# A change to a kernel

A Trainium2 kernel in raw Bass. Each change is traced through the code before it is run; then its result is given, and at the end why.

## The inputs

From the reference program:

~~~python
D_MODEL = 1024
BATCH = 1
SEQ = 1024
DEPTH = 2
DEC_BATCH = 1
DEC_SEQ = 64
PAST_LEN = 1024
CHUNK = 64
D_MIX = D_MODEL
A_WIDTH = D_MIX // 2
A_BLOCKS = 8
A_BLOCK_W = A_WIDTH // A_BLOCKS
CONV_W = 4
LRU_C = 8.0
B_HEAD_DIM = 64
B_WIDTH = D_MIX // 4
B_HEADS = B_WIDTH // B_HEAD_DIM
IDX_HEADS = 8
IDX_DIM = 32
TOPK_MAX = 256
C_HALF = 32
C_HEAD_DIM = 2 * C_HALF
C_WIDTH = D_MIX // 4
C_HEADS = C_WIDTH // C_HEAD_DIM
Q_BLOCK = 128
EPS = 1e-6
IN_SIZES = (A_WIDTH, A_WIDTH, B_WIDTH, B_WIDTH, B_WIDTH, B_WIDTH, IDX_HEADS * IDX_DIM, IDX_DIM, IDX_HEADS,
            C_WIDTH, C_WIDTH, C_WIDTH, C_WIDTH)
D_IN = sum(IN_SIZES)
kernel_name = 'hybrid_rglru_dsa_diffattn_stream_step'
~~~

The reference program's inputs, by name, type and shape:

~~~text
x_prompt: float32 [1, 1024, 1024]
x_sample: float32 [1, 64, 1024]
cache_a_conv: float32 [2, 1, 3, 512]
state_a_h: float32 [2, 1, 512]
cache_b_k: float32 [2, 1, 1024, 4, 64]
cache_b_v: float32 [2, 1, 1024, 4, 64]
cache_b_kidx: float32 [2, 1, 1024, 32]
cache_c_k: float32 [2, 1, 1024, 4, 64]
cache_c_v: float32 [2, 1, 1024, 4, 64]
norm_pre: float32 [2, 1024]
norm_post: float32 [2, 1024]
w_in: float32 [2, 1024, 3368]
w_out: float32 [2, 1024, 1024]
a_conv_w: float32 [2, 4, 512]
a_conv_b: float32 [2, 512]
a_rg_w: float32 [2, 8, 64, 64]
a_rg_b: float32 [2, 512]
a_in_w: float32 [2, 8, 64, 64]
a_in_b: float32 [2, 512]
a_lambda: float32 [2, 512]
c_lam_q1: float32 [2, 32]
c_lam_k1: float32 [2, 32]
c_lam_q2: float32 [2, 32]
c_lam_k2: float32 [2, 32]
c_subln: float32 [2, 64]
~~~

## The kernel

This version passes the check below. Parts that the changes do not touch are left out, as marked.

~~~python
import concourse.bass as bass
from concourse import mybir
from contextlib import ExitStack
DEPTH = 2
P = 128
DM = 1024
KT = DM // P
NPR, NSA = 1024, 64
N = NPR + NSA
NT = 9
SAMPLE = NT - 1
PAST = 1024
AW = 512
AJ = AW // P
TAPS = 4
AXW = (TAPS - 1) + NPR + (TAPS - 1) + NSA
ACW = AXW - (TAPS - 1)
AS0 = NPR + TAPS - 1
HB, DB = 4, 64
HC, DC = 4, 64
CHALF = 32
HI, DI = 8, 32
TOPK = 256
EPS = 1e-6
LRU_C = 8.0
BW = 256
UW = 256
BANK = 512
LOWEST = -3.4028234663852886e38
MASKED = -1e30
UNITS = ["iq", "ik", "ax0", "ax1", "ag0", "ag1", "ck", "cq", "bk", "bq", "bv", "bg", "cv", "cg"]
RING = 2
C_CONVW, C_CONVB, C_RB, C_IB, C_LAM, C_BUF, C_H0 = 0, 16, 20, 24, 28, 32, 44
C_GPRE, C_INIT, C_LAMV, C_SUB = 48, 56, 58, 58 + 4 * CHALF
C_N = C_SUB + DC
def rows(t):
    return P if t < SAMPLE else NSA
def width(t):
    return P * (t + 1) if t < SAMPLE else PAST + NSA
def pieces(w):
    return [(c, min(BANK, w - c)) for c in range(0, w, BANK)]
def even_pieces(w):
    n = -(-w // BANK)
    assert w % (2 * n) == 0 or w == PAST + NSA
    return [(c, BANK * i, min(-(-w // n) + -(-w // n) % 2, w - c)) for i, c in
            enumerate(range(0, w, -(-w // n) + -(-w // n) % 2))]
SCORED = [t for t in range(NT) if width(t) > TOPK]
SC0, _at = {}, 0
for _t in SCORED:
    SC0[_t] = _at
    _at += width(_t)
SCW = _at
IXW = SCW // 2 + N
ORDER = [0, 1, 2, SAMPLE, 3, 4, 5, 6, 7]
BITS = 31
SPLITS = [8, 8, BITS - 16]
def schedule():
    units = [(t, kind, h) for t in ORDER for kind in "CB" for h in range(4)]
    steps = []
    per = 8
    waiting = []
    def qk(i):
        return [("qk", i, m) for m in range(2 if units[i][1] == "C" else 1)]
    steps += qk(0)
    for i, (t, kind, h) in enumerate(units):
        nk = -(-width(t) // P)
        groups = [("tr", i, g) for g in range(-(-nk // 4))]
        nxt = qk(i + 1) if i + 1 < len(units) else []
        if nxt:
            steps.append(nxt.pop(0))
        if i:
            steps.append(("pv", i - 1))
        while groups or nxt:
            if groups:
                steps.append(groups.pop(0))
            if nxt:
                steps.append(nxt.pop(0))
        if i % per == 1 and i >= per:
            steps.append(("ytr", i // per - 1))
            waiting.append(i // per - 1)
        if i > per * (ORDER.index(SAMPLE) + 1) + 2 and i % per in (3, 5, 7) and waiting:
            steps.append(("proj", waiting.pop(0)))
    steps.append(("pv", len(units) - 1))
    steps.append(("ytr", NT - 1))
    for n in waiting + [NT - 1]:
        steps.append(("proj", n))
    return units, steps
ATT, STEPS = schedule()
SLOTJOBS = [("xt", t) for t in range(NT)] + [("fm", "iq", 0), ("fm", "iq", 1), ("fm", "ik", 0), ("iwt",), ("iw",)]
for _t in SCORED:
    SLOTJOBS += [("iqs", _t, 0), ("iqs", _t, 1)] if _t == SCORED[0] else []
    for _h in range(HI):
        SLOTJOBS.append(("ix", _t, _h))
        if _h in (3, 5) and _t != SCORED[-1]:
            SLOTJOBS.append(("iqs", SCORED[SCORED.index(_t) + 1], _h // 4))
SLOTJOBS += [("fm", u, s) for u in UNITS[2:6] for s in range(2)]
SLOTJOBS += [("ga", j, g) for j in range(AJ) for g in range(2)]
SLOTJOBS += [("fm", u, s) for u in UNITS[6:10] for s in range(2)]
TMG = [(0, 4), (4, 8), (8, 9)]
SLOTJOBS += [("tm", u, g) for u in UNITS[10:] for g in range(len(TMG))]
SLOTJOBS += [s for s in STEPS if s[0] in ("qk", "proj")]
SLOT = {k: n for n, k in enumerate(SLOTJOBS)}
UNIT_END = {u: ("fm", u, 1) for u in UNITS[:10]} | {u: ("tm", u, 2) for u in UNITS[10:]} | {"ik": ("iwt",)}
MAPS = [s for s in STEPS if s[0] == "qk"]
TJOB = {k: n for n, k in enumerate([s for s in STEPS if s[0] in ("tr", "ytr")])}
def groups_of(i):
    return -(-(-(-width(ATT[i][0]) // P)) // 4)
def build(nc, x0, w_in, acst, gate_w, npost, w_out, ckT, kidxT, vcache,
          y, o_k, o_ik, o_v, o_conv, o_h):
    f32, bf16, i32, u16 = mybir.dt.float32, mybir.dt.bfloat16, mybir.dt.int32, mybir.dt.uint16
    ALU = mybir.AluOpType
    ACT = mybir.ActivationFunctionType
    X = mybir.AxisListType.X
    ctx = ExitStack()
    with ctx:
        f32r = mybir.dt.float32r
        room = [nc.sbuf_base]
        def region(name, cols):
            at = (room[0] + 31) // 32 * 32
            room[0] = at + 4 * cols
            return nc.alloc_sbuf_tensor_at(name, [P, cols], f32, offset=at), at
        def rounded(name, cols, at):
            return nc.alloc_sbuf_tensor_at(name, [P, cols], f32r, offset=at)
        def sb(name, cols, dt=f32):
            at = (room[0] + 31) // 32 * 32
            room[0] = at + cols * (2 if dt == bf16 else 4)
            return nc.alloc_sbuf_tensor_at(name, [P, cols], dt, offset=at)
# ... lines 128 to 135 left out
        r_res, at_res = region("r_res", DM)
        gpost = sb("gpost", DM)
# ... lines 138 to 151 left out
        wo = r_xn[:, 0:KT * DM].rearrange("p (k n) -> p k n", k=KT)
        qk = r_qk[:, :].rearrange("p (c n) -> p c n", c=8)
# ... lines 154 to 164 left out
        yTb = r_ax[:, 0:4 * N].rearrange("p (c n) -> p c n", c=4)
        ag = r_ag[:, :].rearrange("p (j n) -> p j n", j=AJ)
# ... lines 167 to 176 left out
        qpb = r_sc[:, 4 * N:4 * N + 4 * P].rearrange("p (h c n) -> p h c n", h=2, c=2)
        ixh = r_ix[:, :].bitcast(bf16)
        unsel = {t: ixh[:, SC0[t]:SC0[t] + width(t)] for t in SCORED}
        eqs = ixh[:, SCW:SCW + N]
        eqn = r_ix[:, :].bitcast(u16)[:, SCW + N:SCW + 2 * N]
        sc = {t: r_sc[:, SC0[t]:SC0[t] + width(t)] for t in SCORED}
        ex = [r_sc[:, b * N:(b + 1) * N] for b in range(4)]
        ring = [r_w[:, b * KT * UW:(b + 1) * KT * UW].rearrange("p (k n) -> p k n", k=KT) for b in range(RING)]
        pT = [r_w[:, b * NT * P:(b + 1) * NT * P].rearrange("p (k n) -> p k n", k=NT) for b in range(2)]
        yt = [r_w[:, 2 * NT * P + b * 512:2 * NT * P + (b + 1) * 512] for b in range(2)]
        ysq = r_w[:, 2 * NT * P + 1024:2 * NT * P + 1024 + DC]
        mixsq = r_w[:, :].bitcast(bf16)[:, 2 * (2 * NT * P + 1024 + DC):2 * (2 * NT * P + 1024 + DC) + DM]
        wg = r_res[:, :].rearrange("p (j g n) -> p j g n", j=AJ, g=2)
        res = r_res
        ssx, rsx = sm[:, 0:NT], sm[:, 16:16 + NT]
        iw = sm[:, 32:32 + NT * HI].rearrange("p (t h) -> p t h", t=NT)
        cnt, need = sm[:, 104:111], sm[:, 112:119]
        bitf = sm[:, 120:121]
        sp4, nsp8 = sm[:, 124:128], sm[:, 220:224]
        spt = sm[:, 128:144].rearrange("p (a j) -> p a j", a=4)
        lams = sm[:, 144:148]
        nlam = sm[:, 148:149]
        negm = sm[:, 152:156]
        den = sm[:, 156:160]
        rden = sm[:, 160:164]
        mixc = sm[:, 164:166]
        msc, rsc = sm[:, 168:172], sm[:, 172:176]
        sso, rso = sm[:, 176:178], sm[:, 178:180]
        hl = sm[:, 184:192].rearrange("p (j g) -> p j g", j=AJ)
        cvl = sm[:, 192:216].rearrange("p (j g c) -> p j g c", j=AJ, g=2)
        lamp = sm[:, 216:217]
        v, smask, cb, kb = smi[:, 0:7], smi[:, 7:14], smi[:, 14:21], smi[:, 21:28]
        bitv = smi[:, 28:29]
        lamjunk = sb("lamjunk", CHALF)
        sub2 = sb("sub2", DC)
        ps = ctx.enter_context(nc.psum_tensor("ps", [P, 8 * BANK], f32))
        slot_ap = [ps[:, 0:3 * BANK], ps[:, 3 * BANK:6 * BANK]]
        tbank = ps[:, 6 * BANK:7 * BANK]
        obank = ps[:, 7 * BANK:7 * BANK + DC]
        SEMS = []
        def sem(name):
            s = ctx.enter_context(nc.semaphore(name))
            SEMS.append(s)
            return s
        filled = [sem("filled_a"), sem("filled_b")]
        drained = [sem("drained_a"), sem("drained_b")]
        t_filled, t_drained = sem("t_filled"), sem("t_drained")
        o_filled, o_drained = sem("o_filled"), sem("o_drained")
        x_in = [sem("x_in0"), sem("x_in1")]
        cst_in, wg_zero, wg_in = sem("cst_in"), sem("wg_zero"), sem("wg_in")
        w_ready = [sem("w_ready0"), sem("w_ready1")]
        ikc_in = sem("ikc_in")
        ss_ready, rs_ready, xs_ready = sem("ss_ready"), sem("rs_ready"), sem("xs_ready")
        rl_used = sem("rl_used")
        pads = sem("pads")
        conv_done, cvl_done = sem("conv_done"), sem("cvl_done")
        sp_e, sp_ready = sem("sp_e"), sem("sp_ready")
        dve_step, pool_step = sem("dve_step"), sem("pool_step")
        tanh_ready, ez_ready, ez1_ready = sem("tanh_ready"), sem("ez_ready"), sem("ez1_ready")
        ikf_ready, high_ready, kc_high, kc_low = sem("ikf_ready"), sem("high_ready"), sem("kc_high"), sem("kc_low")
        qc_ready, qb_ready, qp_zero = sem("qc_ready"), sem("qb_ready"), sem("qp_zero")
# ... lines 238 to 250 left out
        setup = ctx.enter_context(nc.semaphore("setup"))
        copied = [ctx.enter_context(nc.semaphore("copied%d" % t)) for t in range(NT)]
        with nc.Block() as block:
            @block.sync
            def _(sp):
                for t in range(NT):
                    sp.dma_start(y[P * t:P * t + rows(t), :], x0[P * t:P * t + rows(t), :]).then_inc(copied[t], 16)
            @block.vector
            def _(dve):
                dve.wait_ge(setup, 4)
                idr = r_xn[:, 0:P]
                nc.vector.tensor_copy(idr, ident[:, :]).then_inc(setup, 1)
                dve.wait_ge(setup, 5)
                fold = r_xn[:, P:P + DI]
                nc.vector.tensor_tensor(fold, idr[:, 0:DI], idr[:, DI:2 * DI], ALU.add).then_inc(setup, 1)
                dve.wait_ge(setup, 6)
                nc.vector.tensor_tensor(fold, fold, idr[:, 2 * DI:3 * DI], ALU.add).then_inc(setup, 1)
                dve.wait_ge(setup, 7)
                nc.vector.tensor_tensor(fold, fold, idr[:, 3 * DI:4 * DI], ALU.add).then_inc(setup, 1)
                dve.wait_ge(setup, 8)
                for n, m in enumerate((selh, sell)):
                    nc.vector.memset(m[:, :].bitcast(f32), 0.0).then_inc(setup, 1)
                    dve.wait_ge(setup, 9 + 3 * n)
                    for g in (n, n + 2):
                        nc.vector.tensor_copy(m[:, DI * g:DI * (g + 1)], fold).then_inc(setup, 1)
            @block.gpsimd
            def _(pool):
                nc.gpsimd.memset(ident[:, :], 0.0).then_inc(setup, 1)
                nc.gpsimd.memset(diagm[:, :], 0.0).then_inc(setup, 1)
                nc.gpsimd.memset(mhalf[:, :], -0.5)
                nc.gpsimd.memset(chunk[:, :], 0.0).then_inc(setup, 1)
                pool.wait_ge(setup, 3)
                nc.gpsimd.memset(chunk[0:64, 64:128], 1.0)
                nc.gpsimd.affine_select(out=ident[:, :], in_=ident[:, :], compare_op=ALU.not_equal, fill=1.0,
                                        base=0, pattern=[[-1, P]], channel_multiplier=1).then_inc(setup, 1)
                nc.gpsimd.affine_select(out=diagm[:, :], in_=diagm[:, :], compare_op=ALU.not_equal, fill=MASKED,
                                        base=0, pattern=[[-1, P]], channel_multiplier=1)
        def on_slot(key, w=3 * BANK, r=P):
            return slot_ap[SLOT[key] % 2][0:r, 0:w]
        def wait_filled(eng, key):
            n = SLOT[key]
            eng.wait_ge(filled[n % 2], n // 2 + 1)
        def wait_drained(eng, key):
            n = SLOT[key]
            eng.wait_ge(drained[n % 2], n // 2 + 1)
        def drains(ins, key):
            return ins.then_inc(drained[SLOT[key] % 2], 1)
        def tokens_ready(eng):
            wait_drained(eng, ("tm", UNITS[-1], 1))
            wait_drained(eng, ("tm", UNITS[-1], 2))
        def sample_v(kt, kind, h):
            col = {"B": 0, "C": 2}[kind] * BW + DB * h
            if kt < PAST // P:
                return vc[:, kt, (0 if kind == "B" else BW) + DB * h:(0 if kind == "B" else BW) + DB * (h + 1)], P
            return vg[0:NSA, SAMPLE, col:col + DB], NSA
        def evac_pT(eng, copy, i, g):
            t = ATT[i][0]
            r, w = rows(t), width(t)
            eng.wait_ge(t_filled, TJOB[("tr", i, g)] + 1)
            if i >= 2 and g == 0:
                eng.wait_ge(o_filled, i - 1)
# ... lines 312 to 316 left out
            if w % P and k1 < 4 * g + 4 and k1 == w // P:
                ins = copy(pT[i % 2][0:w % P, k1, 0:r], src[0:w % P, k1 - k0, 0:r])
            ins.then_inc(t_drained, 1)
        def combine(dve, link, i, f):
            t, kind, h = ATT[i]
# ... lines 322 to 324 left out
            for m in range(maps):
                wait_drained(dve, ("qk", i, m))
            d = [den[0:r, (f + m) % 4:(f + m) % 4 + 1] for m in range(2)]
            rr = [rden[0:r, 2 * (i % 2) + m:2 * (i % 2) + m + 1] for m in range(2)]
# ... lines 329 to 337 left out
        def divide(dve, i, link):
            t, kind, h = ATT[i]
            n, r = i // 8, rows(t)
            vec = nc.vector
            dve.wait_ge(o_filled, i + 1)
            if n >= 2 and kind == "C" and h == 0:
                dve.wait_ge(t_filled, TJOB[("ytr", n - 2)] + 1)
            if kind == "C" and h == 0 and n >= 1:
                dve.wait_ge(y_ready, 2 * n - 1)
            col = (BW if kind == "C" else 0) + DC * h
            yy = yt[n % 2][0:r, col:col + DC]
            vec.tensor_scalar(yy, obank[0:r, :], rden[0:r, 2 * (i % 2):2 * (i % 2) + 1], None,
                              ALU.mult).then_inc(o_drained, 1)
            dve.wait_ge(o_drained, i + 1)
            if kind == "C":
                vec.scalar_tensor_tensor(ysq[0:r, :], yy, 1.0 / DC, yy, ALU.mult, ALU.mult,
                                         accum_out=msc[0:r, h:h + 1]).then_inc(yh_ready, 1)
        with nc.Fori(0, DEPTH) as layer:
            with nc.Block() as block:
                @block.sync
                def _(sp):
                    def load_x(t):
                        r0 = P * t
                        if t >= 2:
                            sp.wait_ge(xs_ready, t - 1)
                        sp.wait_ge(copied[t], 16)
                        sp.dma_start(xt[t % 2][0:rows(t), :], y[r0:r0 + rows(t), :]).then_inc(x_in[t % 2], 16)
                    def load_unit(u):
                        if u >= RING:
                            wait_filled(sp, UNIT_END[UNITS[u - RING]])
                        sp.dma_start(ring[u % RING], w_in[layer, u]).then_inc(w_ready[u % RING], 16)
# ... lines 369 to 378 left out
                    for half in range(2):
                        hp = slice(64 * half, 64 * half + 64)
                        sp.dma_start(wg[hp, :, :, 64 * half:64 * half + 64], gate_w[layer, half])\
                          .then_inc(wg_in, 16)
                    sp.dma_start(gpost[:, :], npost[layer]).then_inc(gpost_in, 16)
                    load_unit(2)
                    sp.wait_ge(ikf_ready, 1)
# ... lines 386 to 405 left out
                    def finish(n):
                        t = ORDER[n]
                        r, r0 = rows(t), P * t
                        if n >= 1:
                            sp.wait_ge(res_ready, n)
                        sp.dma_start(xres[0:r, :], y[r0:r0 + r, :]).then_inc(xres_in, 16)
                    def store(n):
                        t = ORDER[n]
                        r, r0 = rows(t), P * t
                        sp.wait_ge(res_ready, n + 1)
                        sp.dma_start(y[r0:r0 + r, :], res[0:r, :]).then_inc(y_stored, 16)
# ... lines 417 to 427 left out
                def _(pool):
                    steps = [0]
                    def link(ins):
                        steps[0] += 1
                        ins.then_inc(pool_step, 1)
                        pool.wait_ge(pool_step, steps[0])
                    nc.gpsimd.memset(r_res[:, :], 0.0).then_inc(wg_zero, 1)
                    for t in range(NT):
                        r = rows(t)
                        pool.wait_ge(ss_ready, t + 1)
                        link(nc.gpsimd.tensor_scalar(rsx[0:r, t:t + 1], ssx[0:r, t:t + 1], 1.0 / DM, EPS,
                                                     ALU.mult, ALU.add))
                        nc.gpsimd.tensor_tensor(rsx[0:r, t:t + 1], rsx[0:r, t:t + 1], mhalf[0:r, 0:1],
                                                ALU.pow).then_inc(rs_ready, 1)
                    pool.wait_ge(cst_in, 16)
                    link(nc.gpsimd.tensor_scalar(sub2[:, :], cst[:, C_SUB:C_SUB + DC],
                                                 cst[:, C_INIT + 1:C_INIT + 2], None, ALU.mult))
                    wait_drained(pool, ("fm", "ax1", 0))
                    wait_drained(pool, ("fm", "ax1", 1))
                    for j in range(AJ):
                        nc.gpsimd.tensor_copy(cvl[:, j, 0, :], ax[j][:, NPR:NPR + 3])
                        ins = nc.gpsimd.tensor_copy(cvl[:, j, 1, :], ax[j][:, AXW - 3:AXW])
                    ins.then_inc(cvl_done, 1)
                    for j in range(AJ):
                        wait_drained(pool, ("ga", j, 1))
                        nc.gpsimd.tensor_tensor(ac[j], ac[j], tw[2 * (j % 2) + 1], ALU.mult).then_inc(gx_done, 1)
                        q = ax[j][:, 0:ACW]
                        pool.wait_ge(tanh_ready, j + 1)
                        nc.gpsimd.tensor_scalar(q, q, 1.0, None, ALU.add).then_inc(ez1_ready, 1)
                        pool.wait_ge(ez1_ready, j + 1)
                        nc.gpsimd.tensor_tensor(q, q, tw[2 * (j % 2)], ALU.mult).then_inc(decay_done, 1)
                    pool.wait_ge(gx_done, AJ)
                    pool.wait_ge(root_ready, 1)
                    for j in range(AJ):
                        nc.gpsimd.tensor_tensor(ac[j], ac[j], tw[j], ALU.mult).then_inc(u_ready, 1)
                    for j in range(AJ):
                        pool.wait_ge(h_ready, 2 * j + 2)
                        if j == 0:
                            wait_drained(pool, ("fm", "ag1", 0))
                            wait_drained(pool, ("fm", "ag1", 1))
                        nc.gpsimd.tensor_tensor(ag[:, j, 0:NPR], ag[:, j, 0:NPR], tw[j][:, 0:NPR], ALU.mult)
                        nc.gpsimd.tensor_tensor(ag[:, j, NPR:N], ag[:, j, NPR:N], tw[j][:, AS0:ACW],
                                                ALU.mult).then_inc(ya_ready, 1)
                    pool.wait_ge(sel_ready, len(SCORED))
                    nc.gpsimd.memset(qpc, 0.0)
                    nc.gpsimd.memset(qpb, 0.0).then_inc(qp_zero, 1)
                    pool.wait_ge(qp_zero, 1)
                    for key in (("fm", "cq", 0), ("fm", "cq", 1), ("fm", "bq", 0), ("fm", "bq", 1)):
                        wait_drained(pool, key)
                    def pad_c(n):
                        t, r = ORDER[n], rows(ORDER[n])
                        if n:
                            wait_filled(pool, ("qk", 8 * n - 5, 1))
                        for g in range(4):
                            rg = slice(CHALF * g, CHALF * (g + 1))
                            ins = nc.gpsimd.tensor_copy(qpc[rg, g // 2, g % 2, :, 0:r],
                                                        qk[rg, QK0["cq"]:QK0["cq"] + 2, P * t:P * t + r])
                            if g < 3:
                                link(ins)
                        ins.then_inc(qc_ready, 1)
                        pool.wait_ge(qc_ready, n + 1)
                    def pad_b(n):
                        t, r = ORDER[n], rows(ORDER[n])
                        if n:
                            wait_filled(pool, ("qk", 8 * n - 1, 0))
                        for g in range(2):
                            rg = slice(DB * g, DB * (g + 1))
                            ins = nc.gpsimd.tensor_copy(qpb[rg, g, :, 0:r],
                                                        qk[rg, QK0["bq"]:QK0["bq"] + 2, P * t:P * t + r])
                            if g < 1:
                                link(ins)
                        ins.then_inc(qb_ready, 1)
                        pool.wait_ge(qb_ready, n + 1)
                    pad_c(0)
                    pad_b(0)
                    for s in STEPS:
# ... lines 504 to 508 left out
                        if s[0] == "pv":
# ... lines 510 to 513 left out
                            yy = yt[n % 2]
                            pool.wait_ge(o_drained, s[1] + 1)
                            if kind == "C":
                                pool.wait_ge(yh_ready, HC * (n + 1))
                                link(nc.gpsimd.tensor_scalar(rsc[0:r, :], msc[0:r, :], EPS, None, ALU.add))
                                link(nc.gpsimd.tensor_tensor(rsc[0:r, :], rsc[0:r, :], mhalf[0:r, :], ALU.pow))
                                c3 = yy[0:r, BW:2 * BW].rearrange("p (h d) -> p h d", h=HC)
                                g3 = vg[0:r, t, 3 * BW:4 * BW].rearrange("p (h d) -> p h d", h=HC)
                                if n == 0:
                                    tokens_ready(pool)
                                link(nc.gpsimd.tensor_tensor(
                                    c3, c3, rsc[0:r, :].unsqueeze(2).to_broadcast([r, HC, DC]), ALU.mult))
                                link(nc.gpsimd.tensor_tensor(
                                    c3, c3, sub2[0:r, :].unsqueeze(1).to_broadcast([r, HC, DC]), ALU.mult))
                                nc.gpsimd.tensor_tensor(c3, c3, g3, ALU.mult).then_inc(y_ready, 1)
                            else:
                                nc.gpsimd.tensor_tensor(yy[0:r, 0:BW], yy[0:r, 0:BW], vg[0:r, t, BW:2 * BW],
                                                        ALU.mult).then_inc(y_ready, 1)
                        elif s[0] == "proj":
                            n = s[1]
                            t = ORDER[n]
                            r = rows(t)
                            b = n % 2
                            pool.wait_ge(sso_ready, n + 1)
                            link(nc.gpsimd.tensor_scalar(rso[0:r, b:b + 1], sso[0:r, b:b + 1], 1.0 / DM, EPS,
                                                         ALU.mult, ALU.add))
                            nc.gpsimd.tensor_tensor(rso[0:r, b:b + 1], rso[0:r, b:b + 1], mhalf[0:r, 0:1],
                                                    ALU.pow).then_inc(rso_ready, 1)
                            wait_drained(pool, s)
                            pool.wait_ge(xres_in, 16 * (n + 1))
                            nc.gpsimd.tensor_tensor(res[0:r, :], res[0:r, :], xres[0:r, :], ALU.add)\
                              .then_inc(res_ready, 1)
                @block.scalar
                def _(act):
                    for t in range(NT):
                        r = rows(t)
                        act.wait_ge(x_in[t % 2], 16 * (t // 2 + 1))
                        if t:
                            act.wait_ge(ss_ready, t)
                        nc.scalar.activation(xsq[0:r, :], xt[t % 2][0:r, :], ACT.Square,
                                             accum_out=ssx[0:r, t:t + 1]).then_inc(ss_ready, 1)
# ... lines 555 to 594 left out
                    def stack_out(t, half):
                        key = ("iqs", t, half)
                        r = rows(t)
                        wait_filled(act, key)
                        if t in SCORED[2:] and half == 0:
                            wait_filled(act, ("ix", SCORED[SCORED.index(t) - 2], HI - 1))
                        src = on_slot(key).rearrange("p (g n) -> p g n", g=3)[:, 0:2, 0:2 * r]\
                            .rearrange("p g (c n) -> p g c n", c=2)
                        drains(nc.scalar.activation(iqs4[SCORED.index(t) % 2][:, 2 * half:2 * half + 2, :, 0:r], src,
                                                    ACT.Copy), key)
# ... lines 605 to 632 left out
                    for j in range(AJ):
                        b = 2 * (j % 2)
                        for g, dst in enumerate((tw[b], tw[b + 1])):
                            key = ("ga", j, g)
                            if j >= 2:
                                act.wait_ge(decay_done if g == 0 else gx_done, j - 1)
                            wait_filled(act, key)
                            bias = cst[:, (C_RB, C_IB)[g] + j:(C_RB, C_IB)[g] + j + 1]
# ... lines 641 to 658 left out
                    for u in UNITS[10:]:
                        for g, (t0, t1) in enumerate(TMG):
# ... lines 661 to 669 left out
                            drains(nc.scalar.activation(vg[0:r, t0:t1, c:c + BW], src, fn), key)
                    act.wait_ge(sel_ready, len(SCORED))
                    nmap = 0
                    for s in STEPS:
                        if s[0] == "qk":
# ... lines 675 to 679 left out
                            if i >= 2:
                                last = TJOB[("tr", i - 2, groups_of(i - 2) - 1)]
                                act.wait_ge(t_filled, last + 1)
                            ins = nc.scalar.activation(ex[2 * (i % 2) + m][0:r, 0:w], on_slot(s, w, r), ACT.Exp,
                                                       bias=negm[0:r, c:c + 1], accum_out=den[0:r, c:c + 1])
                            drains(ins, s)
                            nmap += 1
                        elif s[0] == "tr" and ATT[s[1]][1] == "C":
                            i, g = s[1], s[2]
                            evac_pT(act, nc.scalar.copy, i, g)
                        elif s[0] == "ytr":
                            n = s[1]
                            t = ORDER[n]
                            r = rows(t)
                            act.wait_ge(t_filled, TJOB[s] + 1)
                            src = tbank.rearrange("p (c n) -> p c n", c=4)[:, :, 0:r]
                            nc.scalar.activation(yTb[:, :, P * t:P * t + r], src, ACT.Copy).then_inc(t_drained, 1)
                        elif s[0] == "proj":
                            n = s[1]
                            r = rows(ORDER[n])
                            wait_filled(act, s)
                            if n >= 1:
                                act.wait_ge(sso_ready, n)
                            if n >= 2:
                                act.wait_ge(rso_ready, n - 1)
                            nc.scalar.activation(mixsq[0:r, :], on_slot(s, DM, r), ACT.Square,
                                                 accum_out=sso[0:r, n % 2:n % 2 + 1]).then_inc(sso_ready, 1)
                @block.vector
                def _(dve):
                    steps = [0]
                    def link(ins):
                        steps[0] += 1
                        ins.then_inc(dve_step, 1)
                        dve.wait_ge(dve_step, steps[0])
                    vec = nc.vector
                    dve.wait_ge(cst_in, 16)
                    for q in range(2):
                        a = cst[:, C_LAMV + 2 * q * CHALF:C_LAMV + (2 * q + 1) * CHALF]
# ... lines 718 to 723 left out
                    def scale_x(t):
                        r = rows(t)
                        dve.wait_ge(rs_ready, t + 1)
                        if t >= 2:
                            n = SLOT[("xt", t - 2)]
                            dve.wait_ge(filled[n % 2], n // 2 + 1)
                        vec.tensor_scalar(xs[t % 2][0:r, :], xt[t % 2][0:r, :], rsx[0:r, t:t + 1], None,
                                          ALU.mult).then_inc(xs_ready, 1)
# ... lines 732 to 797 left out
                    def count(bound, last_inc):
                        for c, t in enumerate(SCORED):
                            b = bound if isinstance(bound, float) else bound[0:rows(t), c:c + 1]
                            ins = vec.tensor_scalar(unsel[t][0:rows(t), :], sc[t][0:rows(t), :], b, None,
                                                    ALU.is_ge, ALU.add, accum_out=cnt[0:rows(t), c:c + 1])
                        return ins
# ... lines 804 to 810 left out
                    def search(rounds):
                        base = steps[0]
                        per = 4
                        with dve.Fori(0, rounds) as i:
                            vec.scalar_tensor_tensor(cb, v, bitv, smask, ALU.bitwise_or, ALU.bitwise_xor)\
                               .then_inc(dve_step, 1)
                            dve.wait_ge(dve_step, i * per + (base + 1))
                            count(cb.bitcast(f32), None).then_inc(dve_step, 1)
                            dve.wait_ge(dve_step, i * per + (base + 2))
                            vec.tensor_scalar(kb, cnt, float(TOPK), bitf, ALU.is_ge, ALU.mult).then_inc(dve_step, 1)
                            dve.wait_ge(dve_step, i * per + (base + 3))
                            vec.tensor_tensor(v, v, kb, ALU.bitwise_or)
                            vec.tensor_scalar(bitv, bitf, 0.5, None, ALU.mult)
                            vec.tensor_scalar(bitf, bitf, 0.5, None, ALU.mult).then_inc(dve_step, 1)
                            dve.wait_ge(dve_step, i * per + (base + 4))
                        steps[0] = base + per * rounds
                    search(SPLITS[0])
# ... lines 828 to 883 left out
                    for s in STEPS:
# ... lines 885 to 895 left out
                               .then_inc(negm_ready, 1)
                            nmap += 1
                        elif s[0] == "tr":
                            i, g = s[1], s[2]
                            if g == 0 and i == len(ATT) - 1:
                                combine(dve, link, i, first[i])
                            if ATT[i][1] == "B":
                                evac_pT(dve, vec.tensor_copy, i, g)
                            if g == 0 and i >= 1:
                                divide(dve, i - 1, link)
                        elif s[0] == "pv" and s[1] == len(ATT) - 1:
                            divide(dve, s[1], link)
                        elif s[0] == "proj":
                            n = s[1]
                            r = rows(ORDER[n])
                            dve.wait_ge(rso_ready, n + 1)
                            if n == 0:
                                dve.wait_ge(gpost_in, 16)
                            else:
                                dve.wait_ge(y_stored, 16 * n)
                            drains(vec.scalar_tensor_tensor(res[0:r, :], on_slot(s, DM, r), rso[0:r, n % 2:n % 2 + 1],
                                                            gpost[0:r, :], ALU.mult, ALU.mult), s)
                @block.tensor
                def _(pe):
                    def wait_free(key):
                        n = SLOT[key]
                        if n >= 2:
                            pe.wait_ge(drained[n % 2], n // 2)
                    def fills(ins, key):
                        ins.then_inc(filled[SLOT[key] % 2], 1)
                    for t in range(NT):
                        r = rows(t)
                        key = ("xt", t)
                        wait_free(key)
                        pe.wait_ge(xs_ready, t + 1)
                        for k in range(KT):
                            ins = nc.tensor.transpose(on_slot(key)[:, P * k:P * k + r], xs[t % 2][0:r, P * k:P * (k + 1)],
                                                      ident[0:r, 0:r])
                        fills(ins, key)
                    def unit_in(u):
                        n = UNITS.index(u)
                        pe.wait_ge(w_ready[n % RING], 16 * (n // RING + 1))
                        return ring[n % RING]
                    def channels(u, s):
                        key = ("fm", u, s)
                        w = unit_in(u)
                        wait_free(key)
                        for c0, cn in pieces(N):
                            for k in range(KT):
                                ins = nc.tensor.matmul(on_slot(key)[:, c0:c0 + cn], w[:, k, P * s:P * (s + 1)],
                                                       xnT[:, k, c0:c0 + cn], start=(k == 0), stop=(k == KT - 1))
                        fills(ins, key)
                    wait_drained(pe, ("xt", NT - 2))
                    wait_drained(pe, ("xt", NT - 1))
                    channels("iq", 0)
                    channels("iq", 1)
# ... lines 952 to 959 left out
                    wait_free(("iw",))
                    wait_drained(pe, ("iwt",))
                    for t in range(NT):
                        ins = nc.tensor.transpose(on_slot(("iw",))[0:rows(t), HI * t:HI * (t + 1)],
                                                  iwT[:, P * t:P * t + rows(t)], ident[0:HI, 0:HI])
                    fills(ins, ("iw",))
                    def stack(t, half):
                        key = ("iqs", t, half)
                        r = rows(t)
                        wait_free(key)
                        for g in (2 * half, 2 * half + 1):
                            rg = slice(DI * g, DI * (g + 1))
                            b0 = BANK * (g % 2)
                            for n, m in enumerate((selh, sell)):
                                ins = nc.tensor.matmul(on_slot(key)[:, b0:b0 + 2 * r], m[rg, :],
                                                       iq3[n][rg, :, P * t:P * t + r], start=(n == 0), stop=(n == 1))
                        fills(ins, key)
                    pe.wait_ge(setup, 14)
                    for key in (("fm", "iq", 0), ("fm", "iq", 1), ("fm", "ik", 0)):
                        wait_drained(pe, key)
                    pe.wait_ge(kc_low, 1)
                    for t in SCORED:
                        r, w = rows(t), width(t)
                        if t == SCORED[0]:
                            stack(t, 0)
                            stack(t, 1)
                        wait_drained(pe, ("iqs", t, 0))
                        wait_drained(pe, ("iqs", t, 1))
                        for h in range(HI):
                            key = ("ix", t, h)
# ... lines 990 to 1007 left out
                    for u in UNITS[2:6]:
                        channels(u, 0)
                        channels(u, 1)
                    pe.wait_ge(wg_in, 32)
                    for j in range(AJ):
                        pe.wait_ge(conv_done, j + 1)
# ... lines 1014 to 1037 left out
                    for s in STEPS:
                        if s[0] == "qk":
# ... lines 1040 to 1042 left out
                            if t == SAMPLE and not seen_sample:
                                pe.wait_ge(kc_in, 32)
                                seen_sample = True
                            wait_free(s)
# ... lines 1047 to 1050 left out
                            if h == 0 and m == 0:
                                pe.wait_ge(qc_ready if kind == "C" else qb_ready, i // 8 + 1)
                            cc = (2 if kind == "C" else 0) + h // 2
                            masked = unsel.get(t) if kind == "B" else None
                            if masked is not None:
                                pe.wait_ge(sel_ready, SCORED.index(t) + 1)
                            parts = pieces(w)
                            if t < SAMPLE and masked is None:
# ... lines 1059 to 1076 left out
                        elif s[0] == "tr":
# ... lines 1078 to 1081 left out
                            if n:
                                pe.wait_ge(t_drained, n)
                            if g == 0:
                                pe.wait_ge(comb_ready, i + 1)
                            for k in range(4 * g, min(4 * g + 4, -(-w // P))):
                                kn = min(P, w - P * k)
# ... lines 1088 to 1090 left out
                        elif s[0] == "pv":
                            i = s[1]
                            t, kind, h = ATT[i]
                            r, w = rows(t), width(t)
                            pe.wait_ge(t_drained, TJOB[("tr", i, groups_of(i) - 1)] + 1)
                            if i:
                                pe.wait_ge(o_drained, i)
                            nk = -(-w // P)
                            for k in range(nk):
# ... lines 1100 to 1105 left out
                                                       start=(k == 0), stop=(k == nk - 1))
                            ins.then_inc(o_filled, 1)
                        elif s[0] == "ytr":
                            n = s[1]
                            t = ORDER[n]
                            r = rows(t)
                            pe.wait_ge(t_drained, TJOB[s])
                            pe.wait_ge(y_ready, 2 * n + 2)
                            for c in range(4):
                                ins = nc.tensor.transpose(tbank[:, P * c:P * c + r],
                                                          yt[n % 2][0:r, P * c:P * (c + 1)], ident[0:r, 0:r])
                            ins.then_inc(t_filled, 1)
                        else:
                            n = s[1]
                            t = ORDER[n]
                            r = rows(t)
                            wait_free(s)
                            pe.wait_ge(t_drained, TJOB[("ytr", n)] + 1)
                            if n == 0:
                                pe.wait_ge(wo_in, 16)
                                pe.wait_ge(ya_ready, AJ)
                            for c0, cn in pieces(DM):
                                for k in range(KT):
                                    yk = ag[:, k, :] if k < AJ else yTb[:, k - AJ, :]
                                    ins = nc.tensor.matmul(on_slot(s)[0:r, c0:c0 + cn], yk[:, P * t:P * t + r],
                                                           wo[:, k, c0:c0 + cn], start=(k == 0), stop=(k == KT - 1))
                            fills(ins, s)
            nums = sorted(s.num for s in SEMS)
            nc.sync.sem_clear(range(nums[0], nums[-1] + 1))
            nc.all_engine_barrier()
def kernel(x_prompt, x_sample, cache_a_conv, state_a_h, cache_b_k, cache_b_v, cache_b_kidx, cache_c_k, cache_c_v,
           norm_pre, norm_post, w_in, w_out, a_conv_w, a_conv_b, a_rg_w, a_rg_b, a_in_w, a_in_b, a_lambda,
           c_lam_q1, c_lam_k1, c_lam_q2, c_lam_k2, c_subln):
    import math
    import numpy as np
    import concourse.bacc as bacc
    from concourse.bass_utils import run_bass_kernel_spmd
    L = DEPTH
    f = np.float32
# ... lines 1145 to 1151 left out
    def cols(name):
        a, n = col[name]
        return w[..., a:a + n]
# ... lines 1155 to 1162 left out
    def channels(a, n):
        return np.asarray(a).reshape(L, n, AJ, P).transpose(0, 3, 1, 2)
# ... lines 1165 to 1176 left out
    def heads_first(a):
        return np.asarray(a).reshape(L, PAST, 2, P).transpose(0, 3, 2, 1)
# ... lines 1179 to 1194 left out
    args = [nc.dram_tensor(n, a.shape, mybir.dt.float32, kind="ExternalInput").ap() for n, a in arrays.items()]
    args += [nc.dram_tensor(n, s, mybir.dt.float32, kind="ExternalOutput").ap() for n, s in outs.items()]
# ... lines 1197 to 1205 left out
    def group(g):
        s = slice(0, NPR) if g == 0 else slice(NPR, N)
        return [c(o_conv[g]), c(o_h[g]), c(o_k[0][:, None, s]), c(o_v[0][:, None, s]), c(o_ik[:, None, s]),
                c(o_k[1][:, None, s]), c(o_v[1][:, None, s])]
    return tuple([c(y[None, 0:NPR]), c(y[None, NPR:N])] + group(0) + group(1))
~~~

## The check

Each version is built for the chip and then run in the instruction-level simulator with its race detector on. The run must end, and the outputs must be finite and agree with the reference within bounds. A version can fail by a data race, a semaphore race, a deadlock, NaN or inf, wrong values, a read of memory that it has not written, or a refusal by the build. The simulator fills memory that was never written with NaN and refuses most reads of bytes that still belong to an earlier tile.

## Change 1, to the kernel above

~~~diff
--- before.py
+++ after.py
@@ -51,39 +51,52 @@
     _at += width(_t)
 SCW = _at
 IXW = SCW // 2 + N
-ORDER = [0, 1, 2, SAMPLE, 3, 4, 5, 6, 7]
+ORDER = [2, SAMPLE, 0, 1, 3, 4, 5, 6, 7]
 BITS = 31
 SPLITS = [8, 8, BITS - 16]
+FIRST_PROJ = 3
+YTR = 2
 def schedule():
     units = [(t, kind, h) for t in ORDER for kind in "CB" for h in range(4)]
     steps = []
     per = 8
     waiting = []
+    finish = []
     def qk(i):
         return [("qk", i, m) for m in range(2 if units[i][1] == "C" else 1)]
+    def some_proj():
+        if not waiting:
+            return []
+        n, q = waiting.pop(0)
+        return [("proj", n, q)] + ([("square", n)] if q == 3 else [])
     steps += qk(0)
     for i, (t, kind, h) in enumerate(units):
         nk = -(-width(t) // P)
         groups = [("tr", i, g) for g in range(-(-nk // 4))]
         nxt = qk(i + 1) if i + 1 < len(units) else []
-        if nxt:
-            steps.append(nxt.pop(0))
+        fill = some_proj() if i >= per * (ORDER.index(SAMPLE) + 1) + FIRST_PROJ else []
+        steps += nxt[:1]
         if i:
             steps.append(("pv", i - 1))
-        while groups or nxt:
-            if groups:
-                steps.append(groups.pop(0))
-            if nxt:
-                steps.append(nxt.pop(0))
-        if i % per == 1 and i >= per:
+        steps += nxt[1:] + fill + groups[:1]
+        if finish and finish[0][1] <= i:
+            steps.append(("rows", finish.pop(0)[0]))
+        if fill and fill[-1][0] == "square":
+            finish.append((fill[-1][1], i + 1))
+        steps += groups[1:]
+        if i % per == YTR and i >= per:
             steps.append(("ytr", i // per - 1))
-            waiting.append(i // per - 1)
-        if i > per * (ORDER.index(SAMPLE) + 1) + 2 and i % per in (3, 5, 7) and waiting:
-            steps.append(("proj", waiting.pop(0)))
+            waiting += [(i // per - 1, q) for q in range(4)]
     steps.append(("pv", len(units) - 1))
+    steps += [("rows", n) for n, _ in finish]
+    while waiting:
+        f = some_proj()
+        steps += f + ([("rows", f[-1][1])] if len(f) > 1 else [])
     steps.append(("ytr", NT - 1))
-    for n in waiting + [NT - 1]:
-        steps.append(("proj", n))
+    waiting += [(NT - 1, q) for q in range(4)]
+    while waiting:
+        f = some_proj()
+        steps += f + ([("rows", f[-1][1])] if len(f) > 1 else [])
     return units, steps
 ATT, STEPS = schedule()
 SLOTJOBS = [("xt", t) for t in range(NT)] + [("fm", "iq", 0), ("fm", "iq", 1), ("fm", "ik", 0), ("iwt",), ("iw",)]
@@ -98,7 +111,7 @@
 SLOTJOBS += [("fm", u, s) for u in UNITS[6:10] for s in range(2)]
 TMG = [(0, 4), (4, 8), (8, 9)]
 SLOTJOBS += [("tm", u, g) for u in UNITS[10:] for g in range(len(TMG))]
-SLOTJOBS += [s for s in STEPS if s[0] in ("qk", "proj")]
+SLOTJOBS += [s for s in STEPS if s[0] == "qk"]
 SLOT = {k: n for n, k in enumerate(SLOTJOBS)}
 UNIT_END = {u: ("fm", u, 1) for u in UNITS[:10]} | {u: ("tm", u, 2) for u in UNITS[10:]} | {"ik": ("iwt",)}
 MAPS = [s for s in STEPS if s[0] == "qk"]
@@ -186,8 +199,10 @@
         yt = [r_w[:, 2 * NT * P + b * 512:2 * NT * P + (b + 1) * 512] for b in range(2)]
         ysq = r_w[:, 2 * NT * P + 1024:2 * NT * P + 1024 + DC]
         mixsq = r_w[:, :].bitcast(bf16)[:, 2 * (2 * NT * P + 1024 + DC):2 * (2 * NT * P + 1024 + DC) + DM]
+        mixsq2 = mixsq.rearrange("p (s b) -> p s b", s=2)
         wg = r_res[:, :].rearrange("p (j g n) -> p j g n", j=AJ, g=2)
         res = r_res
+        res2, gpost2 = (a[:, :].rearrange("p (s b) -> p s b", s=2) for a in (r_res, gpost))
         ssx, rsx = sm[:, 0:NT], sm[:, 16:16 + NT]
         iw = sm[:, 32:32 + NT * HI].rearrange("p (t h) -> p t h", t=NT)
         cnt, need = sm[:, 104:111], sm[:, 112:119]
@@ -213,6 +228,7 @@
         slot_ap = [ps[:, 0:3 * BANK], ps[:, 3 * BANK:6 * BANK]]
         tbank = ps[:, 6 * BANK:7 * BANK]
         obank = ps[:, 7 * BANK:7 * BANK + DC]
+        mixb = ps[:, 0:6 * BANK].rearrange("p (s b) -> p s b", s=2)[:, :, 2 * BANK:3 * BANK]
         SEMS = []
         def sem(name):
             s = ctx.enter_context(nc.semaphore(name))
@@ -222,6 +238,7 @@
         drained = [sem("drained_a"), sem("drained_b")]
         t_filled, t_drained = sem("t_filled"), sem("t_drained")
         o_filled, o_drained = sem("o_filled"), sem("o_drained")
+        mix_filled, mix_drained = sem("mix_filled"), sem("mix_drained")
         x_in = [sem("x_in0"), sem("x_in1")]
         cst_in, wg_zero, wg_in = sem("cst_in"), sem("wg_zero"), sem("wg_in")
         w_ready = [sem("w_ready0"), sem("w_ready1")]
@@ -529,17 +546,19 @@
                             else:
                                 nc.gpsimd.tensor_tensor(yy[0:r, 0:BW], yy[0:r, 0:BW], vg[0:r, t, BW:2 * BW],
                                                         ALU.mult).then_inc(y_ready, 1)
-                        elif s[0] == "proj":
+                        elif s[0] == "square":
                             n = s[1]
-                            t = ORDER[n]
-                            r = rows(t)
+                            r = rows(ORDER[n])
                             b = n % 2
                             pool.wait_ge(sso_ready, n + 1)
                             link(nc.gpsimd.tensor_scalar(rso[0:r, b:b + 1], sso[0:r, b:b + 1], 1.0 / DM, EPS,
                                                          ALU.mult, ALU.add))
                             nc.gpsimd.tensor_tensor(rso[0:r, b:b + 1], rso[0:r, b:b + 1], mhalf[0:r, 0:1],
                                                     ALU.pow).then_inc(rso_ready, 1)
-                            wait_drained(pool, s)
+                        elif s[0] == "rows":
+                            n = s[1]
+                            r = rows(ORDER[n])
+                            pool.wait_ge(mix_drained, n + 1)
                             pool.wait_ge(xres_in, 16 * (n + 1))
                             nc.gpsimd.tensor_tensor(res[0:r, :], res[0:r, :], xres[0:r, :], ALU.add)\
                               .then_inc(res_ready, 1)
@@ -694,15 +713,15 @@
                             act.wait_ge(t_filled, TJOB[s] + 1)
                             src = tbank.rearrange("p (c n) -> p c n", c=4)[:, :, 0:r]
                             nc.scalar.activation(yTb[:, :, P * t:P * t + r], src, ACT.Copy).then_inc(t_drained, 1)
-                        elif s[0] == "proj":
+                        elif s[0] == "square":
                             n = s[1]
                             r = rows(ORDER[n])
-                            wait_filled(act, s)
+                            act.wait_ge(mix_filled, n + 1)
                             if n >= 1:
                                 act.wait_ge(sso_ready, n)
                             if n >= 2:
                                 act.wait_ge(rso_ready, n - 1)
-                            nc.scalar.activation(mixsq[0:r, :], on_slot(s, DM, r), ACT.Square,
+                            nc.scalar.activation(mixsq2[0:r, :, :], mixb[0:r, :, :], ACT.Square,
                                                  accum_out=sso[0:r, n % 2:n % 2 + 1]).then_inc(sso_ready, 1)
                 @block.vector
                 def _(dve):
@@ -905,7 +924,7 @@
                                 divide(dve, i - 1, link)
                         elif s[0] == "pv" and s[1] == len(ATT) - 1:
                             divide(dve, s[1], link)
-                        elif s[0] == "proj":
+                        elif s[0] == "rows":
                             n = s[1]
                             r = rows(ORDER[n])
                             dve.wait_ge(rso_ready, n + 1)
@@ -913,8 +932,9 @@
                                 dve.wait_ge(gpost_in, 16)
                             else:
                                 dve.wait_ge(y_stored, 16 * n)
-                            drains(vec.scalar_tensor_tensor(res[0:r, :], on_slot(s, DM, r), rso[0:r, n % 2:n % 2 + 1],
-                                                            gpost[0:r, :], ALU.mult, ALU.mult), s)
+                            vec.scalar_tensor_tensor(res2[0:r, :, :], mixb[0:r, :, :],
+                                                            rso[0:r, n % 2:n % 2 + 1], gpost2[0:r, :, :],
+                                                     ALU.mult, ALU.mult).then_inc(mix_drained, 1)
                 @block.tensor
                 def _(pe):
                     def wait_free(key):
@@ -1115,21 +1135,29 @@
                                 ins = nc.tensor.transpose(tbank[:, P * c:P * c + r],
                                                           yt[n % 2][0:r, P * c:P * (c + 1)], ident[0:r, 0:r])
                             ins.then_inc(t_filled, 1)
-                        else:
-                            n = s[1]
+                        elif s[0] == "proj":
+                            n, part = s[1], s[2]
                             t = ORDER[n]
                             r = rows(t)
-                            wait_free(s)
-                            pe.wait_ge(t_drained, TJOB[("ytr", n)] + 1)
-                            if n == 0:
+                            if part == 0:
+                                if n:
+                                    pe.wait_ge(mix_drained, n)
+                                else:
+                                    last = 8 * ORDER.index(SAMPLE) + 7
+                                    wait_drained(pe, ("qk", last, 0))
+                                    wait_drained(pe, ("qk", last - 1, 0))
+                                pe.wait_ge(t_drained, TJOB[("ytr", n)] + 1)
+                            if n == 0 and part == 0:
                                 pe.wait_ge(wo_in, 16)
                                 pe.wait_ge(ya_ready, AJ)
-                            for c0, cn in pieces(DM):
-                                for k in range(KT):
-                                    yk = ag[:, k, :] if k < AJ else yTb[:, k - AJ, :]
-                                    ins = nc.tensor.matmul(on_slot(s)[0:r, c0:c0 + cn], yk[:, P * t:P * t + r],
-                                                           wo[:, k, c0:c0 + cn], start=(k == 0), stop=(k == KT - 1))
-                            fills(ins, s)
+                            c0, k0 = BANK * (part // 2), KT // 2 * (part % 2)
+                            for k in range(k0, k0 + KT // 2):
+                                yk = ag[:, k, :] if k < AJ else yTb[:, k - AJ, :]
+                                ins = nc.tensor.matmul(mixb[0:r, part // 2, :],
+                                                       yk[:, P * t:P * t + r], wo[:, k, c0:c0 + BANK],
+                                                       start=(k == 0), stop=(k == KT - 1))
+                            if part == 3:
+                                ins.then_inc(mix_filled, 1)
             nums = sorted(s.num for s in SEMS)
             nc.sync.sem_clear(range(nums[0], nums[-1] + 1))
             nc.all_engine_barrier()
~~~

### Trace

1. The diff, hunk by hunk.
- `ORDER` becomes [2, SAMPLE, 0, 1, 3, ...]. `schedule()` splits `proj` into four parts per n and adds `square` and `rows` steps, and `ytr` moves to i % 8 == 2.
- `SLOTJOBS` keeps only `qk` from STEPS, so `proj` no longer takes a slot.
- `mixsq2`, `res2` and `gpost2` are [P, 2, 512] views of existing buffers. `mixb` is PSUM banks 2 and 5.
- Semaphores `mix_filled` and `mix_drained` are new.
- Pool: the `proj` branch becomes `square` (rso) and `rows` (the add of xres, waiting on `mix_drained`).
- ScalarE: the square reads `mixb` after `mix_filled`.
- VectorE: `rows` writes `res2` from `mixb` and increments `mix_drained`.
- PE: `proj` parts 0..3, four matmuls each. Part 0 waits, part 3 increments `mix_filled`.

2. Views. `ps[:, 0:3072]` split as s=2, b=1536, columns 1024:1536 gives columns 1024..1535 (bank 2) and 2560..3071 (bank 5). Each matmul writes 512 fp32, exactly one bank. `res2` is [P, 2, 512] over 1024 columns and matches `mixb` element for element. The VectorE op has one PSUM tensor input plus an SBUF tensor and a scalar, which the Trainium skill's PSUM page allows (at most one tensor input from PSUM). Shapes close.

3. Do score slots still touch banks 2 and 5 while a projection is there? Widths: t=2 gives 384, SAMPLE 1088 (three banks), t=7 gives 1024 (two banks). After SAMPLE no unit reaches a third bank. The first projection waits `last = 8 * 1 + 7 = 15`, on `("qk", 15, 0)` and `("qk", 14, 0)`. Both are B units with one map, so their slot numbers are consecutive and cover both parities. ScalarE's `drains(ins, s)` follows its read. The overlap closes.

4. Accumulation. Part 0 has k 0..3 with start at k=0, and part 1 has k 4..7 with stop. Parts 2 and 3 do the same in bank 5. Transposes, scores and pv matmuls between the parts go to banks 0, 1, 3, 4, 6, 7, so no start flag clears bits in banks 2 or 5. This closes.

5. Semaphores across layers. `mix_filled` and `mix_drained` are made by `sem()`, so they are in SEMS and inside the cleared range. Per layer each reaches NT = 9. This closes.

6. The step order by hand, with 8 units per tile, C for i%8 < 4 and B for i%8 >= 4. `ytr` at i=10 adds (0, 0..3) to `waiting`, and at i=18 adds (1, 0..3). `fill` is taken from i >= 8*(1+1)+3 = 19:
- i=19: proj(0,0)
- i=20: proj(0,1)
- i=21: proj(0,2)
- i=22: proj(0,3), square(0); after the `rows` test, `finish.append((0, 23))`.
- i=23: `fill` = [proj(1,0)], since n=1's parts have been in `waiting` since i=18.

At i=23 the list receives `steps += nxt[:1]`, then pv(22), then `steps += nxt[1:] + fill + groups[:1]`, then rows(0), because `finish[0][1] <= i` reads 23 <= 23. The sequence is qk(24,0), pv(22), qk(24,1), proj(1,0), tr(23,0), rows(0).

7. Does proj(1,0) wait for something later in the list? On PE, part 0 with n=1 executes `pe.wait_ge(mix_drained, n)`, so it needs mix_drained >= 1. The only increment is in VectorE's `rows` branch, `.then_inc(mix_drained, 1)`, and the first is rows(0). PE stands before tr(23,0) until rows(0) has completed.

8. Can VectorE reach rows(0) without tr(23,0)? It walks the same STEPS in order. At tr(23,0), i=23 has 23 % 8 = 7, kind "B", h=3, tile ORDER[2] = 0, width 128, one group. The printed line is `if ATT[i][1] == "B": evac_pT(dve, vec.tensor_copy, i, g)`. The printed part of `evac_pT` opens with `eng.wait_ge(t_filled, TJOB[("tr", i, g)] + 1)`. That value is reached only when PE has issued tr(23,0), because TJOB numbers `tr` and `ytr` in list order and each printed `t_filled` increment is PE's own. Some lines of the PE `tr` branch and `evac_pT` are left out, but none can move a transpose ahead of PE's blocked wait in program order.

9. The cycle is therefore:
- PE at proj(1,0) waits for mix_drained 1.
- VectorE at tr(23,0) waits for t_filled of tr(23,0), ahead of rows(0).
- PE would issue tr(23,0) only after proj(1,0).

Neither side has another source for its count. Had unit 23 been of kind C, ScalarE would evacuate and VectorE would do only divide(22), which needs pv(22). That step precedes proj(1,0), so a C unit would pass. Unit 23 is B, so that escape is absent.

10. Can something earlier stop the run? At i=19..22 proj(0,0) waits on drains of units 14 and 15, the evacuation of ytr(0) issued at i=10, `wo_in` and `ya_ready`. None depends on a later VectorE step. Square(0) on ScalarE waits mix_filled 1, given by proj(0,3) ahead of it, and Pool's square waits sso_ready 1. These move. The new place of qk(i+1,1) before tr(i,0) needs drains of maps two slots earlier, whose ScalarE waits concern tr(i-2) or earlier, so it moves too. `combine` is partly left out and nothing rests on it.

11. `ORDER` with tile 2 first: Pool's pads and ScalarE wait for all `sel_ready`, PE waits `kc_in` at SAMPLE, and `y`, yTb and ag are indexed by t. No unwritten read appears in the printed lines. SP's lines after `store` are left out.

12. Weighing. Bank sharing, accumulation flags and counts all close. The wait of proj(1,0) for rows(0), with the B-unit evacuation between them on VectorE, forms a cycle on every schedule in the first layer. The forecast is that the run stops there before any output can be compared.

Verdict before the run: it deadlocks (chance of passing: 3 in 100).

### Result

The version deadlocked.

~~~text
DeadlockException: Deadlock detected!
simulate(): machine quiescent with 5 timeline(s) still parked — deadlock:
  Core 0: DVE waits for PE, PE waits for DVE.
  The program has branches, so an instruction said to be still to come may never run.
  Core 0: DVE is stuck at I-2577 (EventSemaphore, just before kernel.py:333): t_filled (Sem104) is 41 and must be >= 42. PE I-4589 (Matmult, kernel.py:1108) adds 1 on each pass of its loop, and PE is stuck in that loop at I-5079; 128 more instructions would add to it.
  Core 0: PE is stuck at I-5079 (EventSemaphore, just before kernel.py:1156): mix_drained (Sem109) is 0 and must be >= 1. DVE I-2584 (TensorScalarPtr, kernel.py:935) would add 1, but comes 4 instructions after I-2577, where DVE is stuck; 8 more instructions would add to it.
  Core 0: SP is stuck at I-355 (DMACopy, kernel.py:433): res_ready (Sem158) is 0 and must be >= 1. PL I-594 (TensorTensor, kernel.py:563) would add 1, but comes 1 instruction after I-593, where PL is stuck; 8 more instructions would add to it.
  Core 0: PL is stuck at I-593 (EventSemaphore, just before kernel.py:563): mix_drained (Sem109) is 0 and must be >= 1. DVE I-2584 (TensorScalarPtr, kernel.py:935) would add 1, but comes 4 instructions after I-2577, where DVE is stuck; 8 more instructions would add to it.
  Core 0: ACT is stuck at I-1329 (EventSemaphore, just before kernel.py:702): negm_ready (Sem151) is 38 and must be >= 39. DVE I-2217 (TensorReduce, kernel.py:914) adds 1 on each pass of its loop, and DVE is stuck in that loop at I-2577; 107 more instructions would add to it.
~~~

## Trying a fix

Steps 6 to 9 found it. PE at 1156 is proj(1,0) with `mix_drained` 0; DVE at 333 is `evac_pT` of tr(23,0), wanting `t_filled` 42. The list must put rows(n) before proj(n+1,0), also at i=27; the tails already do.

~~~diff
--- before.py
+++ after.py
@@ -79,7 +79,8 @@
         if i:
             steps.append(("pv", i - 1))
-        steps += nxt[1:] + fill + groups[:1]
+        steps += nxt[1:]
         if finish and finish[0][1] <= i:
             steps.append(("rows", finish.pop(0)[0]))
+        steps += fill + groups[:1]
         if fill and fill[-1][0] == "square":
             finish.append((fill[-1][1], i + 1))
~~~

At i=23 rows(0) now precedes proj(1,0) and tr(23,0). VectorE needs only `rso_ready` from square(0) at i=22, so `mix_drained` reaches 1 and PE proceeds. At i=27 the order holds likewise, with `y_stored` fed by the earlier rows. Counts and banks are unchanged. The risk is a fault in later units or the second layer that the deadlock hid, likely in left-out lines; the printed waits suggest none. Chance of passing: 87 in 100.

The patched version passed the check.

The pass bears out the cause and runs both layers to the end; on a chip it was not run. The patch cures the cycle and gives up the work of tr(i,0) on VectorE ahead of rows at i=23, 27, 31 and every eighth unit after; from i=31 on, no projection part stands there to require it. By the printed lines, the "must" of the try does not hold at i=27: unit 27 is of kind C, so at tr(27,0) VectorE does only divide(26), which needs pv(26), and pv(26) stands ahead of proj(2,0). A version that reorders only i=23 was not run. "VectorE needs only `rso_ready`" is false: rows(0) also waits for `gpost_in` 16.

## Why change 1 failed

The rule comes from the code: each engine takes its waits in program order, so a step that waits may stand in the shared list ahead of the step that gives its increment only if the giving engine can get there without a wait for work behind the blocked one. Before the change, one `proj` entry held PE's fill and VectorE's drain, so the drain preceded the next fill. On a chip, the Trainium skill's page on debugging hangs names an unsatisfiable set of semaphore waits as a cause (not run).

The trace in hindsight. The forecast was right, and by the real cause: steps 6 to 9 hold. Step 8 rested partly on left-out lines of `evac_pT` and the `tr` branch; the message confirms it. The remark in step 9 about a C unit was not tested alone, since the patched version also moves rows(1) ahead of proj(2,0) at i=27. The first run stopped at proj(1,0), after the parts of proj(0) had been issued but before any output could be compared, so it does not settle the bank sharing and accumulation of steps 3 and 4; the patched version keeps `mixb` in banks 2 and 5 and passes, which supports both.

To carry over. When a change reorders a step list that several engines walk, check for each wait that the step giving its increment can be reached by its engine without passing a step that waits on work behind that same wait. Try each engine assignment, here the B units that VectorE evacuates.
